# A change to a kernel

A Trainium2 kernel in raw Bass. Each change is traced through the code before it is run; then its result is given, and at the end why.

## The inputs

From the reference program:

~~~python
D_MODEL = 1024
BATCH = 1
SEQ = 128
DEPTH = 2
DEC_BATCH = 1
DEC_SEQ = 256
PAST_LEN = 128
GRID_W = 64
N_MIXERS = 2
N_HGRN_LAYERS = (DEPTH + 1) // 2
N_ATTN_LAYERS = DEPTH // 2
HGRN_HEADS = D_MODEL // 128
HGRN_DK = D_MODEL // HGRN_HEADS
HGRN_DV = D_MODEL // HGRN_HEADS
HGRN_CHUNK = 32
DIFF_HEADS = 8
DIFF_QK_DIM = D_MODEL // (2 * DIFF_HEADS)
DIFF_V_DIM = D_MODEL // DIFF_HEADS
ROPE_THETA = 10000.0
Q_BLOCK = 128
MOE_GROUPS = 4
MOE_EXPERTS_PER_GROUP = 4
MOE_N_EXPERTS = MOE_GROUPS * MOE_EXPERTS_PER_GROUP
MOE_TOP_K = 2
MOE_D_FF = D_MODEL // 2
EPS = 1e-6
kernel_name = "hybrid_hgrn2_diffattn_hmoe_diffusion_step"
~~~

The reference program's inputs, by name, type and shape:

~~~text
x_prompt: float32 [1, 128, 1024]
x_sample: float32 [1, 256, 1024]
c: float32 [1, 1024]
cache_k: float32 [1, 1, 128, 8, 2, 64]
cache_v: float32 [1, 1, 128, 8, 128]
state_hgrn: float32 [1, 1, 2, 8, 128, 128]
c_ctx: float32 [1024]
norm_g: float32 [2, 2, 1024]
w_ada: float32 [2, 1024, 6144]
b_ada: float32 [2, 6144]
hgrn_w_in: float32 [1, 1024, 5120]
hgrn_lb_logits: float32 [1, 2, 1024]
hgrn_onorm_g: float32 [1, 128]
hgrn_w_out: float32 [1, 1024, 1024]
attn_w_qkv: float32 [1, 1024, 3072]
attn_qn_g: float32 [1, 64]
attn_kn_g: float32 [1, 64]
attn_lambda: float32 [1, 4, 64]
attn_subln_g: float32 [1, 128]
attn_w_out: float32 [1, 1024, 1024]
moe_w_group: float32 [2, 1024, 4]
moe_b_group: float32 [2, 4]
moe_w_expert: float32 [2, 1024, 16]
moe_b_expert: float32 [2, 16]
moe_w_gate: float32 [2, 16, 1024, 512]
moe_w_up: float32 [2, 16, 1024, 512]
moe_w_down: float32 [2, 16, 512, 1024]
~~~

## The kernel

This version passes the check below. Parts that the changes do not touch are left out, as marked.

~~~python
from contextlib import ExitStack
import numpy as np
import concourse.bass as bass
from concourse import mybir
ALU = mybir.AluOpType
ACT = mybir.ActivationFunctionType
F32 = mybir.dt.float32
I32 = mybir.dt.int32
U8 = mybir.dt.uint8
X_AXIS = mybir.AxisListType.X
P = 128
D = 1024
KC = D // P
T = 3
TOK = T * P
HEADS = 8
# ... lines 17 to 24 left out
DQK = 64
# ... lines 26 to 34 left out
SIDE = (0, 1, 1)
# ... lines 36 to 38 left out
    at = 0
# ... lines 40 to 55 left out
    half = DQK // 2
# ... lines 57 to 87 left out
def trunk(nc, a, out):
    with ExitStack() as ctx:
# ... lines 90 to 95 left out
        xn = sb("xn", [P, T, D])
        uT = sb("uT", [P, KC, TOK])
# ... lines 98 to 102 left out
        small = sb("small", [P, 32])
# ... lines 104 to 108 left out
        mod = sb("mod", [P, 2, KC, 2])
# ... lines 110 to 118 left out
        bank = [ctx.enter_context(nc.psum_tensor(f"bank{b}", [P, 512], F32)) for b in range(8)]
        def const(name):
            return con[:, CONST[name][0]:CONST[name][1]]
        ident, tri, iota, ones = const("ident"), const("tri"), const("iota"), const("ones")
# ... lines 123 to 135 left out
        signals = dict(
            squares=("squares", 0, 6), squares2=("squares", 3, 6),
            mean_ready=("mean", 0, 7), o_mean=("mean", 3, 7), mean2=("mean", 4, 7),
            root=("root", 0, 7), o_root=("root", 3, 7), root2=("root", 4, 7),
            xn_ready=("xn_ready", 0, 6), xn2_ready=("xn_ready", 3, 6),
            xT_done=("xT_done", 0, 18), oT_done=("xT_done", 6, 18), xT2_done=("xT_done", 12, 18),
# ... lines 142 to 148 stand in the diff
            expert_centred=("expert_centred", 0, 1), expert_exp=("expert_exp", 0, 1), selected=("selected", 0, 1),
            rank_mm=("rank_mm", 0, 1), h_T=("h_T", 0, 6), h_act=("h_act", 0, 6))
        shared = {name: sem(name) for name in sorted({v[0] for v in signals.values()})}
        S = [{k: sem(f"{k}{n}") for k in (
# ... lines 153 to 156 left out
        for n in range(2):
            S[n].update({name: shared[v[0]] for name, v in signals.items()})
        def need(eng, n, name, count):
            _, before, each = signals[name]
            eng.wait_ge(S[n][name], count + before + n * each)
        hg = {k: sem(f"hg_{k}") for k in (
            "states_in", "qzz", "q_ready", "zf_ready", "zb_ready", "v_ready",
# ... lines 164 to 166 left out
        at = {k: sem(f"at_{k}") for k in (
            "cache_in", "proj", "squares", "meansq", "root", "normed", "turned", "qkT", "v_ready",
# ... lines 169 to 172 left out
        uses_before = [[5, 5, 2, 2, 7, 7], [2, 2, 5, 5, 1, 1]]
        full_before = [[80, 80, 32, 32, 304, 304], [32, 32, 80, 80, 16, 16]]
        PARTS = (("moe_w_gate", 0), ("moe_w_up", 0), ("moe_w_gate", 1), ("moe_w_up", 1), ("moe_w_down", 0), ("moe_w_down", 1))
        PART_SLOTS = ((0, 1, 2, 3, 4, 5), (4, 5, 2, 3, 0, 1))
# ... lines 177 to 182 stand in the diff
            return dict(q=t("q", [P, 2, TOK]), ff=t("ff", [P, 2, TOK]), kf=t("kf", [P, 2, TOK]),
                        fb=t("fb", [P, 2, TOK]), kb=t("kb", [P, 2, TOK]), kd=t("kd", [P, TOK]),
                        qaf=t("qaf", [P, TOK]), qab=t("qab", [P, TOK]), tf=t("tf", [P, TOK]), tb=t("tb", [P, TOK]),
                        att=t("att", [P, TOK]), v=t("v", [P, 2, T, P]), kbT=t("kbT", [P, 4, P]),
                        s1=t("s1", [P, 2, P]), sout=t("sout", [P, 2 * HEADS, P]), s0=t("s0", [P, 2 * HEADS, P]),
                        raw=t("raw", [P, 2, 512]), sg=t("sg", [P, 2, 512]))
        def attn_memory(stack):
            def t(name, shape, dt=F32):
                return sb("at_" + name, shape, dt, stack)
            return dict(qT=t("qT", [P, HEADS, T, P]), kT=t("kT", [P, HEADS, 4, P]), v=t("v", [P, T + 1, D]),
                        raw=t("raw", [P, 2, 512]), mod=t("mod", [P, 2, 512]))
        def moe_memory(stack):
            def t(name, shape, dt=F32):
                return sb("moe_" + name, shape, dt, stack)
            return dict(h=t("h", [P, T, D]), lg=t("lg", [P, T, 20]),
# ... lines 198 to 200 left out
                        here=t("here", [P, 2, T]), below=t("below", [P, 2, T]), rowf=t("rowf", [P, 2, T]),
# ... lines 202 to 214 left out
        HG, AT, MOE = mem["hgrn"], mem["attn"], mem["moe0"]
        MOE["diag"] = MOE["own"][:, 0, :].rearrange("p (b n) -> p b n", b=2)
        HG["diag"] = HG["s0"][:, HEADS:2 * HEADS, :].rearrange("p (b h) d -> p b (h d)", b=2)
        AT["sq"] = xn[:, 0, :].rearrange("p (b n) -> p b n", b=2)
        AT["kp"] = xn[:, 1, :].rearrange("p (b n) -> p b n", b=2)
        AT["ck"] = xn[:, 2, :]
        at_tmp = uT[:, :, :].rearrange("p k t -> p (k t)")
# ... lines 222 to 227 left out
        def passes(eng, n):
            eng.wait_ge(S[n]["passes_ready"], 1)
            return eng.value_load(npass[0:1, n:n + 1], min_val=1, max_val=6)
        def expert_passes(eng, n, before, body, after=None):
# ... lines 232 to 247 left out
        def _(sp):
            def ada(n, slot, blk, turn, layer=0):
                if turn > 0:
                    sp.wait_ge(used[layer][slot], turn)
                src = a["w_ada"][n].rearrange("(p k) (b n) -> p k b n", k=KC, b=12)
                sp.dma_start(cols(slot), src[:, :, blk, :]).then_inc(full[layer][slot], 16)
            def block512(n, slot, w, blk, turn):
                sp.wait_ge(used[n][slot], turn)
                src = w.rearrange("(k p) (b n) -> p k b n", p=P, n=512)
                sp.dma_start(cols(slot), src[:, :, blk, :]).then_inc(full[n][slot], 16)
            def head(h, slot, turn):
                if not isinstance(turn, int) or turn > 0:
                    sp.wait_ge(used[0][slot], turn)
                src = a["hgrn_w_in"][0].rearrange("(k p) (f h n) -> p k f h n", p=P, f=5, h=HEADS)
                for f in range(4):
                    sp.dma_start(head_cols(slot)[:, :, f, :], src[:, :, f, h, :]).then_inc(full[0][slot], 16)
            def experts(n):
                def body(i, it, first, last):
                    for at, (slot, (name, e)) in enumerate(zip(PART_SLOTS[n], PARTS)):
# ... lines 267 to 269 left out
            def expert_weights(n, i, it, slot, name, e):
                sp.wait_ge(used[n][slot], it + uses_before[n][slot])
                w = a[name][n, 2 * i + e]
                if name == "moe_w_down":
                    dst, src = down_rows(slot), w.rearrange("(g p j) n -> p g j n", g=2, j=2)
                else:
# ... lines 276 to 287 stand in the diff
            block512(0, 2, a["hgrn_w_in"][0], 8, 1)
            block512(0, 3, a["hgrn_w_in"][0], 9, 1)
            for i in range(3):
                for b in range(2):
                    ada(0, b, 4 + 2 * i + b, i + 1)
                for b in range(2):
                    head(2 * i + 2 + b, 4 + b, i + 1)
            for b in range(2):
                ada(0, b, 10 + b, 4)
            for b in range(EARLY):
                ada(1, 4 + b % 2, b, 4 + b // 2)
# ... lines 299 to 301 left out
            for b, slot in enumerate(QKV_SLOTS):
                sp.wait_ge(used[0][slot], count * PAIRS + uses_before[0][slot])
                src = a["attn_w_qkv"][0].rearrange("(k p) (b n) -> p k b n", p=P, n=512)
                sp.dma_start(cols(slot), src[:, :, b, :]).then_inc(full[1][slot], 16)
            for b in range(2):
                block512(1, OUT_SLOT[1] + b, a["attn_w_out"][0], b, 1)
            for b in range(2):
                ada(1, 2 + b, EARLY + b, 1, 1)
            for slot, (name, e) in zip(PART_SLOTS[1][0:2], PARTS[0:2]):
                expert_weights(1, 0, 0, slot, name, e)
            for b in range(2, 12 - EARLY):
                ada(1, 2 + b % 2, EARLY + b, 1 + b // 2, 1)
            count = experts(1)
            for t in range(T):
                sp.wait_ge(S[1]["added"], count * T + t)
# ... lines 317 to 320 left out
        def _(pe):
            mm = nc.tensor.matmul
            def ada_block(slot, turn, to):
                pe.wait_ge(full[0][slot], 16 * (turn + 1))
                modulation_products(slot, to).then_inc(used[0][slot], 1)
# ... lines 326 to 331 left out
            def turn_rows(raw, b, to):
                for j in range(4):
                    last = nc.tensor.transpose(bank[to][:, j * P:(j + 1) * P], raw[:, b, j * P:(j + 1) * P], ident)
                return last
# ... lines 336 to 360 stand in the diff
                if blk >= 1:
                    pe.wait_ge(hg["next_raw"], blk)
                modulation_products(slot, 0).then_inc(used[0][slot], 1)
            def early_turn(blk):
                pe.wait_ge(hg["next_raw"], blk + 1)
                turn_rows(HG["sg"], blk % 2, (1, 2, 3, 0)[blk]).then_inc(hg["next_T"], 1)
# ... lines 367 to 382 left out
            def late_product(h):
                slot = 2 + h % 2
                pe.wait_ge(full[1][slot], 16 * (h // 2 + 2))
                if h >= 1:
                    need(pe, 1, "mod_raw", h)
                modulation_products(slot, 4).then_inc(used[1][slot], 1)
            def late_turn(h):
                need(pe, 1, "mod_cols", EARLY + h)
                turn_mod(1, EARLY + h, AT["mod"], h % 2, 5, h + 1)
            def gate(n, raw, which, q, to):
                need(pe, n, "diag", 4 * which + q + 1)
                if q >= 1:
                    need(pe, n, "gate_ready", 4 * which + q)
                mm(bank[to][:, :], ones, raw[:, q % 2, :], start=True, stop=True).then_inc(S[n]["gate_mm"], 1)
            def turn_tile(n, done, src, t, banks):
                for part in range(2):
                    for j in range(4):
                        k = 4 * part + j
                        last = nc.tensor.transpose(bank[banks[part]][:, j * P:(j + 1) * P],
                                                   src[:, t, k * P:(k + 1) * P], ident)
                    last.then_inc(S[n][done], 1)
            def out_tile(n, t, half):
# ... lines 405 to 414 left out
                last.then_inc(S[n]["out_mm"], 1)
                if t == T - 1:
                    nc.tensor.drain().then_inc(used[n][slot], 1)
            def logits(n, t):
# ... lines 419 to 423 left out
                last.then_inc(S[n]["logit_mm"], 1)
            def token_rows(n, t):
                for half in range(2):
# ... lines 427 to 432 left out
                    last.then_inc(S[n]["h_T"], 1)
# ... lines 434 to 451 left out
            def experts(n):
# ... lines 453 to 502 left out
                def body(i, it, first, last):
# ... lines 504 to 512 left out
                    if last:
                        pe.wait_ge(s["placed"], at_pass[0] * PLACED + LAST_WEIGHTED)
                        for t in range(T):
                            turned = nc.tensor.transpose(bank[0][:, t * P:(t + 1) * P], m["gw"][:, t, :, :], ident)
                        turned.then_inc(s["last_mm"], 1)
                    gate_up(1, 0, it)
                    if opening:
                        gate(n, m["diag"], 1, 2, 6)
# ... lines 521 to 523 left out
                    if opening:
                        gate(n, m["diag"], 1, 3, 6)
                    pe.wait_ge(s["h_ready"], it * 2 + 2)
                    for e in range(2):
                        for j in range(2):
                            turned = nc.tensor.transpose(
                                bank[4][:, 256 * e + j * P:256 * e + (j + 1) * P],
                                m["hh"][:, e, :].rearrange("p (c two) -> p two c", two=2)[:, j, :], ident)
# ... lines 532 to 549 left out
                        mine.then_inc(s["last_mm"], 1)
                expert_passes(pe, n, before, body, after)
            pe.wait_ge(small_in, 48)
            nc.tensor.transpose(bank[4][:, 0:32], small_rows[:, :], ident[0:32, 0:32])
# ... lines 554 to 560 stand in the diff
                    pe.wait_ge(full[0][4 + b], turn * 64 + 64)
                if part < 6:
                    f = (0, 2, 3)[part // 2]
                    to = bank[part // 2]
                    if part % 2 == 0:
                        pe.wait_ge((hg["q_ready"], hg["zf_ready"], hg["zb_ready"])[part // 2], h)
                    for k in range(4 * (part % 2), 4 * (part % 2) + 4):
                        last = mm(to[:, 0:TOK], w[:, k, f, :], uT[:, k, :], start=(k == 0), stop=(k == KC - 1))
                    if part % 2 == 1:
                        last.then_inc(hg["qzz"], 1)
                else:
                    if part == 6:
                        pe.wait_ge(hg["v_ready"], h)
                    tiles, ks = {6: ((0, 1), range(KC)), 7: ((2,), range(4)), 8: ((2,), range(4, KC))}[part]
                    for t in tiles:
                        for k in ks:
                            last = mm(bank[3][:, t * P:(t + 1) * P], uT[:, k, t * P:(t + 1) * P], w[:, k, 1, :],
                                      start=(k == 0), stop=(k == KC - 1))
                    if part == 8:
                        last.then_inc(used[0][4 + b], 1)
# ... lines 581 to 585 left out
            def blocks3(to, lhs, rhs, size):
                for t in range(T):
                    for g in range(P // size):
                        here = slice(t * P + g * size, t * P + (g + 1) * size)
                        last = mm(to[g * size:(g + 1) * size, here], lhs[:, here], rhs[:, here], start=True, stop=True)
                return last
            def both3(to, kf, qf, kb, qb, half):
                for t in range(T):
                    for lo in range(t * P, t * P + P, 2 * half):
                        left, right = slice(lo, lo + half), slice(lo + half, lo + 2 * half)
# ... lines 596 to 599 left out
            def scan(h, b, turn, following, before):
# ... lines 601 to 629 left out
                need(pe, 0, "mod_cols", h + 4)
                for n, (k, t) in enumerate(((kf, 0), (kb, 0), (kf, 1), (kb, 2))):
                    last = nc.tensor.transpose(bank[6][:, n * P:(n + 1) * P], k[:, t * P:(t + 1) * P], ident)
# ... lines 633 to 636 left out
                pe.wait_ge(hg["v_ready"], h + 1)
                for n, t in enumerate((0, 0, 1, 2)):
# ... lines 639 to 646 left out
                for t, (sf, sbk) in ((1, (HG["s0"][:, h, :], HG["s1"][:, 1, :])),
                                     (2, (HG["s1"][:, 0, :], HG["s0"][:, h + HEADS, :]))):
                    to, here = bank[7][:, t * P:(t + 1) * P], slice(t * P, (t + 1) * P)
                    mm(to, HG["att"][:, here], HG["v"][:, b, t, :], start=True, stop=False)
                    mm(to, HG["qaf"][:, here], sf, start=False, stop=False)
# ... lines 652 to 660 stand in the diff
            for i in range(1, 3):
                scan(i * 2, 0, i, lambda part: proj(i * 2 + 1, 1, i, part), i * 2 - 1)
                scan(i * 2 + 1, 1, i, lambda part: proj(i * 2 + 2, 0, i + 1, part), i * 2)
            scan(6, 0, 3, lambda part: proj(7, 1, 3, part), 5)
            scan(7, 1, 3, early_part, 6)
            turn_mod(0, 11, raw, 1, 6, 12)
            def g_tile(t, half):
# ... lines 668 to 672 left out
                for k in range(KC):
                    last = mm(bank[4 + half][:, :], uT[:, k, t * P:(t + 1) * P], cols(2 + half)[:, k, :],
# ... lines 675 to 678 left out
            need(pe, 1, "mod_cols", EARLY)
            g_tile(0, 0)
            gate(0, HG["diag"], 0, 0, 2)
            g_tile(0, 1)
            gate(0, HG["diag"], 0, 1, 3)
            g_tile(1, 0)
            g_tile(1, 1)
            gate(0, HG["diag"], 0, 2, 2)
            pe.wait_ge(hg["gated"], 2)
            turn_tile(0, "oT_done", xn, 0, (0, 1))
            gate(0, HG["diag"], 0, 3, 3)
# ... lines 690 to 694 left out
            turn_tile(0, "oT_done", xn, 1, (0, 1))
# ... lines 696 to 707 left out
            raw = AT["raw"]
            for t, banks in enumerate(((6, 4), (2, 3), (5, 7))):
                need(pe, 1, "xn_ready", t + 1)
                turn_tile(1, "xT_done", xn, t, banks)
            def turn_heads(m):
                pe.wait_ge(at["normed"], m + 1)
                if m >= 2:
                    pe.wait_ge(at["qkT"], m - 1)
                src = AT["kp"][:, (m // 3) % 2, :] if m >= 6 and m % 3 == 0 else AT["sq"][:, m % 2, :]
# ... lines 717 to 719 left out
            for m, slot in enumerate(QKV_SLOTS):
                pe.wait_ge(full[1][slot], 16)
                for t in range(T):
# ... lines 723 to 726 left out
                    if b >= 2:
                        if b - 2 < 12:
                            pe.wait_ge(at["normed"], b - 1)
                        else:
                            pe.wait_ge(at["v_ready"], b - 2 - 12 + 1)
# ... lines 732 to 734 left out
                    last.then_inc(at["proj"], 1)
# ... lines 736 to 738 left out
            pe.wait_ge(at["v_ready"], 6)
# ... lines 740 to 806 left out
        def _(act):
            A = nc.scalar.activation
            def square(n, name, t):
                A(xn[:, t, :], x[:, t, :], ACT.Square, accum_out=stat[:, 0, t:t + 1]).then_inc(S[n][name], 1)
            def root(n, ready, name, t):
                need(act, n, ready, t + 1)
                A(stat[:, 2, t:t + 1], stat[:, 1, t:t + 1], ACT.Sqrt).then_inc(S[n][name], 1)
            def head_root(n):
                need(act, n, "o_mean", 1)
                A(stat[:, 2, 0:24], stat[:, 1, 0:24], ACT.Sqrt).then_inc(S[n]["o_root"], 1)
            def modulate(n, done, name, t, src):
                need(act, n, done, 2 * t + 1)
                c = SIDE[t]
                for k in range(4):
                    last = A(uT[:, k, t * P:(t + 1) * P], bank[src][:, k * P:(k + 1) * P], ACT.Identity,
                             bias=mod[:, 0, k, c:c + 1], scale=mod[:, 1, k, c:c + 1])
                last.then_inc(S[n][name], 1)
            def raw_out(n, raw, b, to, slot, uses, turned):
                act.wait_ge(used[0][slot], uses)
                if turned is not None:
                    need(act, n, "mod_T", turned)
                A(raw[:, b, :], bank[to][:, :], ACT.Copy).then_inc(S[n]["mod_raw"], 1)
            def gate_out(n, which, q, src):
                c, half = divmod(q, 2)
                need(act, n, "gate_mm", 4 * which + q + 1)
                A(gates[:, c, 512 * half:512 * half + 512], bank[src][:, :], ACT.Copy).then_inc(S[n]["gate_ready"], 1)
            def turned_out(n, t, src):
                need(act, n, "oT_done", 2 * t + 1)
                A(uT[:, 0:4, t * P:(t + 1) * P], bank[src][:, :].rearrange("p (k n) -> p k n", k=4), ACT.Identity,
                  scale=head_gain[:, n:n + 1]).then_inc(S[n]["oT_act"], 1)
            def token_rows(n, t):
                for half in range(2):
                    need(act, n, "h_T", 2 * t + half + 1)
                    src = bank[2 if half == 0 else (0, 6, 0)[t]]
                    A(permuted(t, half), src[:, :].rearrange("p (j q k) -> p j q k", j=4, k=KC), ACT.Copy)\
                        .then_inc(S[n]["h_act"], 1)
            def second_square(n, t):
                need(act, n, "x_updated", 2 * t + 2)
# ... lines 845 to 851 stand in the diff
                second_square(n, 2)
                token_rows(n, 1)
                modulate(n, "xT2_done", "uT2_act", 2, 0)
                token_rows(n, 2)
            def experts(n):
                s, m = S[n], MOE
                need(act, n, "group_centred", 1)
                A(m["t4"][:, 1, :, :], m["t4"][:, 0, :, :], ACT.Exp).then_inc(s["group_exp"], 1)
                need(act, n, "expert_centred", 1)
                A(m["t4"][:, 6, :, :], m["t4"][:, 5, :, :], ACT.Exp).then_inc(s["expert_exp"], 1)
                def rows(it):
                    act.wait_ge(s["gathered"], it * 2 + 1)
                    A(m["xe"][:, 0:4, :], bank[0][:, :], ACT.Copy).then_inc(s["xe_act"], 1)
# ... lines 865 to 868 left out
                def body(i, it, first, last):
                    written = at_pass[0] * WRITES + i
                    opening = first and isinstance(it, int)
                    for e in range(2):
# ... lines 873 to 875 left out
                        if last and e == 1:
                            act.wait_ge(s["last_mm"], at_pass[0] * LAST_MM + 1)
                            A(m["wc"][:, :], bank[0][:, 0:TOK], ACT.Copy).then_inc(s["wc_ready"], 1)
                        up = PART_SLOTS[n][2 * e + 1]
                        act.wait_ge(used[n][up], it + (uses_before[n][up] + 1))
                        A(m["sg"][:, e, :], bank[2 + e][:, 0:256], ACT.Silu).then_inc(s["silu"], 1)
# ... lines 882 to 886 left out
                    A(m["hT"][:, :, :, :].rearrange("p e j n -> p (e j n)"), bank[4][:, :], ACT.Copy)\
# ... lines 888 to 891 left out
                    A(m["oe"][:, 0, :], bank[5][:, :], ACT.Copy).then_inc(s["oe_ready"], 1)
                    for slot in PART_SLOTS[n][4:6]:
                        act.wait_ge(used[n][slot], it + (uses_before[n][slot] + 1))
                    A(m["oe"][:, 1, :], bank[7][:, :], ACT.Copy).then_inc(s["oe_ready"], 1)
# ... lines 896 to 906 left out
            A(c_sig[:, :, :], c_raw[:, :, :], ACT.Sigmoid).then_inc(c_sigmoid, 1)
            act.wait_ge(x_in, 32)
            for t in range(T):
# ... lines 910 to 920 stand in the diff
                    act.wait_ge(hg["o_done"], heads_done)
                A(HG["q"][:, b, :], bank[0][:, 0:TOK], ACT.Copy).then_inc(hg["q_ready"], 1)
                act.wait_ge(hg["qzz"], h * 3 + 2)
                A(HG["ff"][:, b, :], bank[1][:, 0:TOK], ACT.Sigmoid)
                A(HG["kf"][:, b, :], bank[1][:, 0:TOK], ACT.Sigmoid, scale=-1.0).then_inc(hg["zf_ready"], 1)
                act.wait_ge(hg["qzz"], h * 3 + 3)
                A(HG["fb"][:, b, :], bank[2][:, 0:TOK], ACT.Sigmoid)
                A(HG["kb"][:, b, :], bank[2][:, 0:TOK], ACT.Sigmoid, scale=-1.0).then_inc(hg["zb_ready"], 1)
            def rest_out(h, b, turn):
                act.wait_ge(hg["kbT"], h + 1)
                A(HG["kbT"][:, :, :], bank[6][:, :], ACT.Copy).then_inc(hg["kbT_ready"], 1)
                raw_out(0, HG["raw"], b, 6, b, turn + 2, h + 3)
            def early_raw(blk):
                act.wait_ge(used[0][4 + blk % 2], 5 + blk // 2)
                if blk >= 2:
                    act.wait_ge(hg["next_T"], blk - 1)
                A(HG["sg"][:, blk % 2, :], bank[0][:, :], ACT.Copy).then_inc(hg["next_raw"], 1)
            def late_raw(h):
# ... lines 939 to 941 left out
                A(AT["mod"][:, h % 2, :], bank[4][:, :], ACT.Copy).then_inc(S[1]["mod_raw"], 1)
# ... lines 943 to 950 left out
            for blk in range(EARLY):
                early_raw(blk)
# ... lines 953 to 956 left out
            def silu_g(m):
# ... lines 958 to 962 left out
                A(HG["sg"][:, m % 2, :], bank[4 + m % 2][:, :], ACT.Silu).then_inc(hg["silu_g"], 1)
# ... lines 964 to 981 left out
            raw = AT["raw"]
            for t in range(2):
                act.wait_ge(S[0]["added"], count * T + t)
                square(1, "squares", t)
            root(1, "mean_ready", "root", 0)
            root(1, "mean_ready", "root", 1)
            act.wait_ge(S[0]["added"], count * T + 2)
# ... lines 989 to 995 stand in the diff
            act.dma_start(AT["ck"], a["cache_k"][0, 0].rearrange("p h c d -> p (h c d)")).then_inc(at["cache_in"], 16)
            for b in range(18):
                act.wait_ge(at["proj"], b + 1)
                if b < 12:
                    if b >= 2:
                        act.wait_ge(at["turned"], b - 1)
                    A(AT["sq"][:, b % 2, :], bank[b % 2][:, :], ACT.Square).then_inc(at["squares"], 1)
                    act.wait_ge(at["meansq"], b + 1)
                    A(stat[:, 2, 0:8], stat[:, 1, 0:8], ACT.Sqrt).then_inc(at["root"], 1)
# ... lines 1005 to 1010 stand in the diff
                    half, t = divmod(rest, T)
                    act.wait_ge(at["turned"], m + 1)
# ... lines 1013 to 1022 stand in the diff
                  ACT.Copy).then_inc(at["ckT_ready"], 1)
            act.wait_ge(at["lam_sum"], 1)
            A(lam[:, 2:4], lam[:, 0:2], ACT.Exp).then_inc(at["lam_exp"], 1)
            units = [(h, t) for h in range(HEADS) for t in range(T)]
            def turned_probs(u):
# ... lines 1028 to 1031 left out
                A(AT["aT"][:, u % 2, 0:n], bank[6][:, 0:n], ACT.Copy).then_inc(at["aT_ready"], 1)
            def head_squares(u):
# ... lines 1034 to 1037 left out
                A(AT["raw"][:, u // 4 % 2, P * (u % 4):P * (u % 4 + 1)], xn[:, t, h * P:(h + 1) * P], ACT.Square,
                  accum_out=ssq[:, 8 * t + h:8 * t + h + 1]).then_inc(at["ssq"], 1)
            for u, (h, t) in enumerate(units):
# ... lines 1041 to 1044 left out
                for c in range(2):
                    last = A(AT["probs"][:, u % 2, c, 0:n], bank[2 * (u % 2) + c][:, 0:n], ACT.Exp,
                             bias=stat[:, 0, 4 * (u % 2) + c:4 * (u % 2) + c + 1], scale=DQK ** -0.5,
# ... lines 1048 to 1072 left out
        def _(dve):
            v = nc.vector
            own = Chain(dve, own_dve[0])
            def mean(n, ready, name, t):
                need(dve, n, ready, t + 1)
                v.tensor_scalar(stat[:, 1, t:t + 1], stat[:, 0, t:t + 1], 1.0 / D, EPS, ALU.mult, ALU.add)\
                    .then_inc(S[n][name], 1)
            def normalise(n, root, name, t):
                need(dve, n, root, t + 1)
                own(v.reciprocal(stat[:, 0, 8 + t:9 + t], stat[:, 2, t:t + 1]))
                v.tensor_scalar(xn[:, t, :], x[:, t, :], stat[:, 0, 8 + t:9 + t], None, ALU.mult).then_inc(S[n][name], 1)
            def block_columns(n, blk, to, count):
                need(dve, n, "mod_T", count)
                turned_columns(n, blk, to)
            def turned_columns(n, blk, to):
                bias = bias_col[:, 48 * n + 4 * blk:48 * n + 4 * blk + 4].unsqueeze(2).broadcast_to([P, 4, 2])
                parts_of = bank[to][:, :].rearrange("p (j g r) -> p j r g", j=4, g=4)[:, :, 0:2, :]
# ... lines 1090 to 1101 stand in the diff
                    need(dve, n, "gate_mm", 4 * which + q - 1)
                v.tensor_tensor(raw[:, q % 2, :].rearrange("p (j m) -> p j m", j=4),
                                ident.unsqueeze(1).broadcast_to([P, 4, P]),
                                parts[n][:, part, 4 * half:4 * half + 4, c].unsqueeze(2).broadcast_to([P, 4, P]),
                                ALU.mult).then_inc(S[n]["diag"], 1)
            def modulate(n, done, name, t, src):
                need(dve, n, done, 2 * t + 2)
                c = SIDE[t]
                for k in range(4, KC):
                    last = v.tensor_scalar(uT[:, k, t * P:(t + 1) * P], bank[src][:, (k - 4) * P:(k - 3) * P],
                                           mod[:, 1, k, c:c + 1], mod[:, 0, k, c:c + 1], ALU.mult, ALU.add)
                last.then_inc(S[n][name], 1)
            def turned_out(n, t, src):
                need(dve, n, "oT_done", 2 * t + 2)
                v.tensor_scalar(uT[:, 4:KC, t * P:(t + 1) * P], bank[src][:, :].rearrange("p (k n) -> p k n", k=4),
                                head_gain[:, n:n + 1], None, ALU.mult).then_inc(S[n]["oT_dve"], 1)
            def update_x(n, tmp, t, half):
                m = 2 * t + half
                here = slice(512 * half, 512 * half + 512)
# ... lines 1121 to 1124 left out
                own(v.tensor_tensor(tmp[:, half, :], bank[4 + half][:, :], gates[:, SIDE[t], here], ALU.mult))
                v.tensor_tensor(x[:, t, here], x[:, t, here], tmp[:, half, :], ALU.add).then_inc(S[n]["x_updated"], 1)
# ... lines 1127 to 1129 left out
            def second_norm_end(n, tmp):
                update_x(n, tmp, 2, 0)
                modulate(n, "xT2_done", "uT2_dve", 1, 7)
                update_x(n, tmp, 2, 1)
                second_norm(n, 2)
                modulate(n, "xT2_done", "uT2_dve", 2, 1)
            def head_mean(n, sums):
                v.tensor_scalar(stat[:, 1, 0:24], sums, 1.0 / P, EPS, ALU.mult, ALU.add).then_inc(S[n]["o_mean"], 1)
            def head_norm(n, tmp):
                for t in range(T):
                    own(v.tensor_tensor(tmp, xn[:, t, :], xn[:, t, :], ALU.mult))
# ... lines 1141 to 1153 left out
            def experts(n):
# ... lines 1155 to 1236 left out
                    own(v.tensor_scalar(flat["here"], flat["first_row"], float(2 * WRITES * SLOTS), None, ALU.is_lt))
# ... lines 1238 to 1251 left out
                    then(v.tensor_scalar(flat["here"], flat["rank"], 0.0, None, ALU.is_ge))
                    then(v.tensor_scalar(flat["below"], flat["rank"], float(SLOTS), None, ALU.is_lt))
                    then(v.tensor_tensor(flat["here"], flat["here"], flat["below"], ALU.mult))
# ... lines 1255 to 1298 left out
                def after(p):
                    for t in range(T):
                        c = 0 if t == 0 else 1
                        own_row, other = m["own"][:, t, :], xn[:, t, :]
# ... lines 1303 to 1305 left out
                        v.scalar_tensor_tensor(other, other, m["hw"][:, 1, t:t + 1], own_row, ALU.mult, ALU.add)\
# ... lines 1307 to 1309 left out
                    for t in range(T):
                        c = 0 if t == 0 else 1
                        dve.wait_ge(s["last_mm"], p * LAST_MM + (t + 2))
                        for half in range(2):
                            here = slice(512 * half, 512 * half + 512)
                            gated = v.tensor_tensor(m["own"][:, t, here], bank[LAST_BANKS[t][half]][:, :], gates[:, c, here],
# ... lines 1316 to 1319 left out
                        v.tensor_tensor(x[:, t, :], x[:, t, :], m["own"][:, t, :], ALU.add).then_inc(s["added"], 1)
# ... lines 1321 to 1327 left out
            own(v.tensor_copy(small[:, :], bank[4][:, 0:32]))
            own(v.tensor_copy(bias_col[:, :], bank[4][:, 32:128]))
            for t in range(T):
# ... lines 1331 to 1342 stand in the diff
                return v.copy_predicated(HG["att"][:, :].rearrange("p (t n) -> p t n", t=T), mask,
                                         src[:, 0:TOK].rearrange("p (t n) -> p t n", t=T))
            def scan(h, b, turn, before):
# ... lines 1346 to 1349 left out
                v.tensor_copy(HG["v"][:, b, :, :], bank[3][:, 0:TOK].rearrange("p (t n) -> p t n", t=T)).then_inc(hg["v_ready"], 1)
# ... lines 1351 to 1358 left out
                if before is not None:
                    block_columns(0, before + 4, 6, before + 5)
                take(bank[4], 2 * LEVELS).then_inc(hg["free_f"], 1)
                for n in range(LEVELS):
                    half, blocks = 1 << n, TOK >> (n + 1)
# ... lines 1364 to 1373 left out
                    v.tensor_tensor(qv[:, :, 1, :], qv[:, :, 1, :],
                                    pair[:, :, 0].unsqueeze(2).broadcast_to([P, blocks, half]), ALU.mult)
                    v.tensor_tensor(kv[:, :, 0, :], kv[:, :, 0, :],
                                    pair[:, :, 1].unsqueeze(2).broadcast_to([P, blocks, half]), ALU.mult)\
# ... lines 1378 to 1394 left out
                v.scalar_tensor_tensor(HG["s1"][:, 1, :], HG["s0"][:, h + HEADS, :], HG["tb"][:, 380:381],
                                       bank[6][:, 3 * P:4 * P], ALU.mult, ALU.add).then_inc(hg["states"], 1)
# ... lines 1397 to 1407 left out
            for blk in range(EARLY):
                dve.wait_ge(hg["next_T"], blk + 1)
                turned_columns(1, blk, (1, 2, 3, 0)[blk])
            block_columns(0, 11, 6, 12)
            dve.wait_ge(hg["o_out"], 8)
            need(dve, 0, "mod_cols", 12)
            gate_diagonal(0, HG["diag"], 2, 0, 0)
            gate_diagonal(0, HG["diag"], 2, 0, 1)
# ... lines 1416 to 1418 left out
            def gated(m):
                t, half = divmod(m, 2)
                here = xn[:, t, 512 * half:512 * half + 512]
                dve.wait_ge(hg["silu_g"], m + 1)
                v.tensor_tensor(here, here, HG["sg"][:, half, :], ALU.mult).then_inc(hg["gated"], 1)
            gated(0)
            gated(1)
            gate_diagonal(0, HG["diag"], 2, 0, 2)
            gate_diagonal(0, HG["diag"], 2, 0, 3)
# ... lines 1428 to 1433 left out
            columns(0, 1, 3, 12)
            dve.wait_ge(hg["gated"], 6)
            update_x(0, HG["sg"], 0, 0)
            update_x(0, HG["sg"], 0, 1)
            turned_out(0, 2, 1)
# ... lines 1439 to 1458 stand in the diff
            l4 = lam_in[:, :, :].rearrange("p (n two) d -> p n two d", two=2)
            own(v.tensor_tensor(lt, l4[:, :, 0, :], l4[:, :, 1, :], ALU.mult))
            v.tensor_reduce(lam[:, 0:2], lt, X_AXIS, ALU.add).then_inc(at["lam_sum"], 1)
# ... lines 1462 to 1465 left out
            for b in range(12):
# ... lines 1467 to 1469 left out
                stage = AT["kp"][:, half, :] if part == 1 and t == 0 else sq
                dve.wait_ge(at["squares"], b + 1)
                own(v.tensor_reduce(stat[:, 0, 0:groups], by_group(sq), X_AXIS, ALU.add))
                v.tensor_scalar(stat[:, 1, 0:groups], stat[:, 0, 0:groups], 1.0 / DQK, EPS, ALU.mult, ALU.add)\
# ... lines 1474 to 1476 left out
                own(v.tensor_tensor(by_group(stage), by_group(bank[b % 2][:, :]),
                                    stat[:, 0, 8:8 + groups].unsqueeze(2).broadcast_to([P, groups, DQK]), ALU.mult))
                last = v.tensor_tensor(by_group(stage), by_group(stage),
                                       qkn_g[:, part, :].unsqueeze(1).broadcast_to([P, groups, DQK]), ALU.mult)
                if t > 0:
# ... lines 1482 to 1486 left out
                    for r in range(2):
                        for h in range(2):
                            last = v.tensor_tensor(rv[:, :, r, h, :], sv[:, :, r, 1 - h, :],
                                                   sin[:, r, h, :].unsqueeze(1).broadcast_to([P, groups, 16]), ALU.mult)
                    own(last)
                    own(v.tensor_tensor(by_group(stage), by_group(stage),
                                        rope[:, t - 1, 0, :].unsqueeze(1).broadcast_to([P, groups, DQK]), ALU.mult))
                    last = v.tensor_tensor(stage, stage, rt, ALU.add)
                last.then_inc(at["normed"], 1)
            dve.wait_ge(at["normed"], 12)
            dve.wait_ge(at["lam_exp"], 1)
            own(v.tensor_tensor(lam[:, 4:5], lam[:, 2:3], lam[:, 3:4], ALU.subtract))
            own(v.tensor_scalar(lam[:, 5:6], lam[:, 4:5], LAM_INIT, -1.0, ALU.add, ALU.mult))
# ... lines 1500 to 1509 left out
            def difference(u):
# ... lines 1511 to 1521 left out
                v.scalar_tensor_tensor(AT["a"][:, u % 2, 0:n], probs[:, 1, :], stat[:, 2, 18 + e:19 + e], probs[:, 0, :],
                                       ALU.mult, ALU.add).then_inc(at["diff"], 1)
            def attended(u):
                h, t = units[u]
                e = 4 * (u % 2)
# ... lines 1527 to 1539 stand in the diff
                    block_columns(1, EARLY + u // 3 - 1, 5, u // 3)
            attended(len(units) - 1)
            block_columns(1, 11, 5, HEADS)
            need(dve, 1, "mod_cols", 12)
            gate_diagonal(1, AT["mod"], 2, 0, 0)
            gate_diagonal(1, AT["mod"], 2, 0, 1)
            columns(1, 1, 3, 12)
# ... lines 1547 to 1552 left out
            gate_diagonal(1, AT["mod"], 2, 0, 2)
            gate_diagonal(1, AT["mod"], 2, 0, 3)
            update_x(1, AT["raw"], 0, 0)
            turned_out(1, 2, 1)
            update_x(1, AT["raw"], 0, 1)
            second_norm(1, 0)
            update_x(1, AT["raw"], 1, 0)
            update_x(1, AT["raw"], 1, 1)
            modulate(1, "xT2_done", "uT2_dve", 0, 1)
            second_norm(1, 1)
            second_norm_end(1, AT["raw"])
            experts(1)
        @block.gpsimd
        def _(pool):
            g = nc.gpsimd
            def scan(h, b):
# ... lines 1569 to 1571 left out
                g.tensor_tensor(HG["kd"][:, :], HG["kf"][:, b, :], kb, ALU.add).then_inc(hg["kd"], 1)
                g.tensor_tensor(HG["qab"][:, :], q, fb, ALU.mult).then_inc(hg["qa_b"], 1)
                tot, lo = fb, 0
                for n in range(LEVELS):
                    half, blocks = 1 << n, TOK >> (n + 1)
# ... lines 1577 to 1605 left out
            def experts(n):
                s, m = S[n], MOE
                table = expert_rows[n].rearrange("e c d -> (e c) d")
                def collect(p):
# ... lines 1610 to 1617 left out
                    for t in range(T):
                        pool.wait_ge(s["placed"], p * PLACED + (LAST_WEIGHTED + 3 * t + 3))
                        g.tensor_tensor(x[:, t, :], x[:, t, :], xn[:, t, :], ALU.add).then_inc(s["row_added"], 1)
# ... lines 1621 to 1652 left out
~~~

## The check

Each version is built for the chip and then run in the instruction-level simulator with its race detector on. The run must end, and the outputs must be finite and agree with the reference within bounds. A version can fail by a data race, a semaphore race, a deadlock, NaN or inf, wrong values, a read of memory that it has not written, or a refusal by the build. The simulator fills memory that was never written with NaN and refuses most reads of bytes that still belong to an earlier tile. The race detector takes semaphore waits and drains, with what follows from them, as order. Queue order serves between TensorE's matmuls and transposes, except in the row-tile case below; on another engine it does not order a compute instruction's write after an earlier compute instruction's read, whatever the distance. It also counts as data races, when nothing orders them, two engines on one PSUM bank and 32-partition quadrant, reads included; two matmuls from different row tiles of one tiling mode into one bank and quadrant; and two Pool instructions in which different Q7 cores both read or both write the same 16 partitions, the cores being counted from each operand's start partition. A wait on an engine's compute instruction covers its earlier compute instructions. Most reads of SBUF or PSUM bytes last written under another tensor's name are refused, padding included.

## Change 1, to the kernel above

~~~diff
--- before.py
+++ after.py
@@ -142,7 +142,7 @@
             uT_act=("uT_act", 0, 9), oT_act=("uT_act", 3, 9), uT2_act=("uT_act", 6, 9),
             uT_dve=("uT_dve", 0, 9), oT_dve=("uT_dve", 3, 9), uT2_dve=("uT_dve", 6, 9),
             mod_raw=("mod_raw", 0, 12), mod_T=("mod_T", 0, 12),
-            mod_cols=("mod_cols", 0, 12), mod_ready=("mod_ready", 0, 2), diag=("diag", 0, 8),
+            mod_cols=("mod_cols", 0, 12), mod_ready=("mod_ready", 0, 3), diag=("diag", 0, 8),
             gate_mm=("gate_mm", 0, 8), gate_ready=("gate_ready", 0, 8), out_mm=("out_mm", 0, 6),
             x_updated=("x_updated", 0, 6), logit_mm=("logit_mm", 0, 3),
             group_centred=("group_centred", 0, 1), group_exp=("group_exp", 0, 1),
@@ -177,6 +177,7 @@
         OUT_SLOT = (4, 0)
         QKV_SLOTS = (0, 1, 2, 3, 4, 5)
         EARLY = 4
+        FIRST_BLOCKS = (0, 2, 1, 3)
         def hgrn_memory(stack):
             def t(name, shape, dt=F32):
                 return sb("hg_" + name, shape, dt, stack)
@@ -276,12 +277,13 @@
                     dst, src = cols(slot), w.rearrange("(p k) n -> p k n", k=KC)
                 sp.dma_start(dst, src).then_inc(full[n][slot], 16)
             x_rows = x[:, :, :]
-            ada(0, 0, 0, 0)
             sp.dma_start(x_rows[:, 0, :], a["x_prompt"][0]).then_inc(x_in, 16)
             sp.dma_start(x_rows[:, 1:3, :], a["x_sample"][0].rearrange("(t p) d -> p t d", p=P)).then_inc(x_in, 16)
-            for blk in range(1, 4):
-                ada(0, blk, blk, 0)
+            ada(0, 0, 0, 0)
+            ada(0, 2, 2, 0)
             head(0, 4, 0)
+            ada(0, 1, 1, 0)
+            ada(0, 3, 3, 0)
             sp.dma_start(masks[:, :, :].rearrange("p n t -> p (n t)"), a["const_mask"]).then_inc(mask_in, 16)
             sp.dma_start(HG["s0"][:, :, :], a["state_hgrn"][0, 0].rearrange("n h p v -> p (n h) v")).then_inc(hg["states_in"], 16)
             head(1, 5, 0)
@@ -336,25 +338,21 @@
             def turn_mod(n, blk, raw, b, to, count):
                 need(pe, n, "mod_raw", count)
                 turn_rows(raw, b, to).then_inc(S[n]["mod_T"], 1)
-            def first_modulation(raw):
-                ada_block(0, 0, 0)
-                ada_block(1, 0, 1)
-                first_turn(0, raw)
-                need(pe, 0, "xn_ready", 1)
-                turn_tile(0, "xT_done", xn, 0, (4, 5))
-                ada_block(2, 0, 2)
-                first_turn(1, raw)
-                need(pe, 0, "xn_ready", 2)
-                turn_tile(0, "xT_done", xn, 1, (0, 1))
-                ada_block(3, 0, 3)
-                first_turn(2, raw)
-                first_turn(3, raw)
-                need(pe, 0, "xn_ready", 3)
-                turn_tile(0, "xT_done", xn, 2, (2, 3))
-            def first_turn(blk, raw):
-                if blk >= 2:
-                    need(pe, 0, "mod_cols", blk - 1)
-                turn_mod(0, blk, raw, blk % 2, 6 + blk % 2, blk + 1)
+            def first_block(at, raw):
+                if at >= 1:
+                    need(pe, 0, "mod_raw", at)
+                ada_block(FIRST_BLOCKS[at], 0, 6)
+            def first_turn(at, raw):
+                if at >= 1:
+                    need(pe, 0, "mod_cols", at)
+                turn_mod(0, None, raw, at % 2, 7, at + 1)
+            def first_features(half):
+                for t in range(T):
+                    need(pe, 0, "xn_ready", t + 1)
+                    for j in range(4):
+                        k = 4 * half + j
+                        last = nc.tensor.transpose(bank[3 + t][:, j * P:(j + 1) * P], xn[:, t, k * P:(k + 1) * P], ident)
+                    last.then_inc(S[0]["xT_done"], 1)
             def early_product(blk):
                 slot = 4 + blk % 2
                 pe.wait_ge(full[0][slot], 256 + 16 * (blk // 2 + 1))
@@ -554,7 +552,14 @@
             nc.tensor.transpose(bank[4][:, 32:128], bias_rows[:, :], ident[0:96, 0:96]).then_inc(small_T, 1)
             pe.wait_ge(c_ready, 1)
             raw = HG["raw"]
-            first_modulation(raw)
+            first_block(0, raw)
+            first_turn(0, raw)
+            first_block(1, raw)
+            first_features(0)
+            first_turn(1, raw)
+            need(pe, 0, "uT_act", 1)
+            need(pe, 0, "uT_dve", 1)
+            first_features(1)
             def proj(h, b, turn, part):
                 w = head_cols(4 + b)
                 if part == 0:
@@ -652,9 +657,16 @@
                     last = mm(to, HG["qab"][:, here], sbk, start=False, stop=True)
                 last.then_inc(hg["o_done"], 1)
                 ada_block(b, turn + 1, 6)
+            proj(0, 0, 0, 0)
+            proj(0, 0, 0, 2)
+            first_block(2, raw)
+            first_turn(2, raw)
+            first_block(3, raw)
+            first_turn(3, raw)
+            proj(0, 0, 0, 4)
             need(pe, 0, "uT_act", T)
             need(pe, 0, "uT_dve", T)
-            for part in range(9):
+            for part in (1, 3, 5, 6, 7, 8):
                 proj(0, 0, 0, part)
             scan(0, 0, 0, lambda part: proj(1, 1, 0, part), None)
             scan(1, 1, 0, lambda part: proj(2, 0, 1, part), 0)
@@ -845,7 +857,7 @@
                 square(n, "squares2", t)
                 root(n, "mean2", "root2", t)
             def second_norm_end(n):
-                need(act, n, "mod_ready", 2)
+                need(act, n, "mod_ready", 3)
                 modulate(n, "xT2_done", "uT2_act", 0, 0)
                 modulate(n, "xT2_done", "uT2_act", 1, 6)
                 token_rows(n, 0)
@@ -910,11 +922,16 @@
                 square(0, "squares", t)
             for t in range(T):
                 root(0, "mean_ready", "root", t)
-            for blk in range(4):
-                raw_out(0, HG["raw"], blk % 2, blk, blk, 1, blk - 1 if blk >= 2 else None)
-            need(act, 0, "mod_ready", 1)
-            for t, src in enumerate((4, 0, 2)):
-                modulate(0, "xT_done", "uT_act", t, src)
+            for half in range(2):
+                for at_block in (2 * half, 2 * half + 1):
+                    raw_out(0, HG["raw"], at_block % 2, 6, FIRST_BLOCKS[at_block], 1, at_block - 1 if at_block >= 2 else None)
+                need(act, 0, "mod_ready", half + 1)
+                need(act, 0, "xT_done", T * half + 1)
+                for j in range(4):
+                    k = 4 * half + j
+                    last = A(uT[:, k, 0:P], bank[3][:, j * P:(j + 1) * P], ACT.Identity,
+                             bias=mod[:, 0, k, 0:1], scale=mod[:, 1, k, 0:1])
+                last.then_inc(S[0]["uT_act"], half + 1)
             def head_out(h, b, heads_done):
                 act.wait_ge(hg["qzz"], h * 3 + 1)
                 if heads_done is not None:
@@ -989,7 +1006,7 @@
             square(1, "squares", 2)
             act.dma_start(AT["v"][:, T, :], a["cache_v"][0, 0].rearrange("p h d -> p (h d)")).then_inc(at["cache_in"], 16)
             root(1, "mean_ready", "root", 2)
-            need(act, 1, "mod_ready", 1)
+            need(act, 1, "mod_ready", 2)
             for t, src in enumerate((6, 2, 5)):
                 modulate(1, "xT_done", "uT_act", t, src)
             need(act, 1, "xT_done", 6)
@@ -1005,6 +1022,9 @@
                 else:
                     half, t = divmod(b - 12, T)
                     A(AT["v"][:, t, 512 * half:512 * half + 512], bank[b % 2][:, :], ACT.Copy).then_inc(at["v_ready"], 1)
+                if b == 16:
+                    act.wait_ge(at["v_ready"], 4)
+                    act.dma_start(out["new_v"][0, 0].rearrange("p h d -> p (h d)"), AT["v"][:, 0, :]).then_inc(at["out"], 16)
                 if 1 <= b <= 12:
                     m = b - 1
                     part, rest = divmod(m, 6)
@@ -1013,10 +1033,10 @@
                     dst = AT["qT"] if part == 0 else AT["kT"]
                     A(dst[:, 4 * half:4 * half + 4, t, :], bank[6 + m % 2][:, :].rearrange("p (j n) -> p j n", j=4),
                       ACT.Copy).then_inc(at["qkT"], 1)
-            act.wait_ge(at["v_ready"], 6)
-            act.dma_start(out["new_v"][0, 0].rearrange("p h d -> p (h d)"), AT["v"][:, 0, :]).then_inc(at["out"], 16)
-            act.dma_start(out["new_k"][0, 0].rearrange("p h c d -> p (h c d)"),
-                          AT["kp"][:, :, :].rearrange("p b n -> p (b n)")).then_inc(at["out"], 16)
+                if b == 10:
+                    act.wait_ge(at["normed"], 10)
+                    act.dma_start(out["new_k"][0, 0].rearrange("p h c d -> p (h c d)"),
+                                  AT["kp"][:, :, :].rearrange("p b n -> p (b n)")).then_inc(at["out"], 16)
             for half in range(2):
                 act.wait_ge(at["ckT"], half + 1)
                 A(AT["kT"][:, 4 * half:4 * half + 4, T, :], bank[6 + half][:, :].rearrange("p (j n) -> p j n", j=4),
@@ -1090,12 +1110,12 @@
                 own(v.tensor_reduce(adaln[:, n, blk, :, :], parts_of, X_AXIS, ALU.add))
                 v.tensor_tensor(adaln[:, n, blk, :, :], adaln[:, n, blk, :, :], bias, ALU.add).then_inc(S[n]["mod_cols"], 1)
             parts = [adaln[:, n, :, :, :].rearrange("p (a b) j c -> p a (b j) c", b=2) for n in range(2)]
-            def columns(n, norm, first_part, blocks):
+            def columns(n, norm, first_part, blocks, steps=1):
                 need(dve, n, "mod_cols", blocks)
                 g = small[:, 16 * n + 8 * norm:16 * n + 8 * norm + 8].unsqueeze(2).broadcast_to([P, KC, 2])
                 v.tensor_copy(mod[:, 0, :, :], parts[n][:, first_part, :, :])
                 v.scalar_tensor_tensor(mod[:, 1, :, :], parts[n][:, first_part + 1, :, :], 1.0, g, ALU.add, ALU.mult)\
-                    .then_inc(S[n]["mod_ready"], 1)
+                    .then_inc(S[n]["mod_ready"], steps)
             def gate_diagonal(n, raw, part, which, q):
                 c, half = divmod(q, 2)
                 if q >= 2:
@@ -1331,12 +1351,23 @@
                 mean(0, "squares", "mean_ready", t)
             for t in range(T):
                 normalise(0, "root", "xn_ready", t)
-            for blk in range(4):
-                block_columns(0, blk, 6 + blk % 2, blk + 1)
-            columns(0, 0, 0, 4)
-            need(dve, 0, "mod_ready", 1)
-            for t, src in enumerate((5, 1, 3)):
-                modulate(0, "xT_done", "uT_dve", t, src)
+            for half in range(2):
+                for at_block in (2 * half, 2 * half + 1):
+                    block_columns(0, FIRST_BLOCKS[at_block], 7, at_block + 1)
+                here = slice(4 * half, 4 * half + 4)
+                need(dve, 0, "mod_cols", 2 * half + 2)
+                v.tensor_copy(mod[:, 0, here, :], parts[0][:, 0, here, :])
+                v.scalar_tensor_tensor(mod[:, 1, here, :], parts[0][:, 1, here, :], 1.0,
+                                       small[:, here].unsqueeze(2).broadcast_to([P, 4, 2]), ALU.add, ALU.mult)\
+                    .then_inc(S[0]["mod_ready"], 1)
+                need(dve, 0, "mod_ready", half + 1)
+                need(dve, 0, "xT_done", T * half + T)
+                for t in (1, 2):
+                    for j in range(4):
+                        k = 4 * half + j
+                        last = v.tensor_scalar(uT[:, k, t * P:(t + 1) * P], bank[3 + t][:, j * P:(j + 1) * P],
+                                               mod[:, 1, k, 1:2], mod[:, 0, k, 1:2], ALU.mult, ALU.add)
+                last.then_inc(S[0]["uT_dve"], half + 1)
             dve.wait_ge(mask_in, 16)
             def take(src, m):
                 mask = masks[:, m, :].unsqueeze(1).broadcast_to([P, T, P])
@@ -1439,20 +1470,20 @@
             second_norm(0, 0)
             update_x(0, HG["sg"], 1, 0)
             update_x(0, HG["sg"], 1, 1)
-            need(dve, 0, "mod_ready", 2)
+            need(dve, 0, "mod_ready", 3)
             modulate(0, "xT2_done", "uT2_dve", 0, 1)
             second_norm(0, 1)
             second_norm_end(0, HG["sg"])
             experts(0)
             own = Chain(dve, own_dve[1])
-            columns(1, 0, 0, 4)
+            columns(1, 0, 0, 4, 2)
             mean(1, "squares", "mean_ready", 0)
             mean(1, "squares", "mean_ready", 1)
             normalise(1, "root", "xn_ready", 0)
             normalise(1, "root", "xn_ready", 1)
             mean(1, "squares", "mean_ready", 2)
             normalise(1, "root", "xn_ready", 2)
-            need(dve, 1, "mod_ready", 1)
+            need(dve, 1, "mod_ready", 2)
             for t, src in enumerate((4, 3, 7)):
                 modulate(1, "xT_done", "uT_dve", t, src)
             lt = AT["rt"][:, 0:2 * DQK].rearrange("p (n d) -> p n d", n=2)
@@ -1527,13 +1558,14 @@
                 dve.wait_ge(at["av"], u + 1)
                 v.tensor_scalar(xn[:, t, h * P:(h + 1) * P], bank[7][:, 0:P], stat[:, 2, 16 + e:17 + e], None,
                                 ALU.mult).then_inc(at["o_out"], 1)
-            dve.wait_ge(at["out"], 32)
             dve.wait_ge(at["ckT_ready"], 2)
             maxima(0)
             for u in range(len(units)):
                 if u + 1 < len(units):
                     maxima(u + 1)
                 difference(u)
+                if u == 2:
+                    dve.wait_ge(at["out"], 32)
                 if u >= 1:
                     attended(u - 1)
                 if u >= 1 and u % 3 == 0:
~~~

### Trace

1. Hunks in order.
 - `signals`: `mod_ready` goes from 2 to 3 counts per layer.
 - `FIRST_BLOCKS=(0,2,1,3)` is new.
 - SP: x loads first, then ada slots 0, 2, head 0 into slot 4, then slots 1, 3.
 - PE: `first_modulation` is replaced by `first_block` (bank 6), `first_turn` (bank 7), `first_features` (banks 3, 4, 5, six `xT_done`).
 - PE: call order changes, with proj(0) parts 0, 2, 4 started early.
 - ACT: `second_norm_end` waits for 3; the first modulation runs in halves, `uT_act` rising by 1 then 2.
 - ACT layer 1: `mod_ready` 2; new_v and new_k DMAs move inside the 18-trip loop.
 - DVE: `columns` gets `steps`; first modulation in halves; layer waits 3 and 2; `at["out"]` wait moves to u==2.

2. `mod_ready` counts. Layer 0: the halves give 1 and 2, `columns(0, 1, 3, 12)` gives 3, and `need(dve, 0, "mod_ready", 3)` matches. Layer 1 has base 3: `columns(1, 0, 0, 4, 2)` gives 5 and `need(..., 1, ..., 2)` waits for 5; `columns(1, 1, 3, 12)` gives 6 and `second_norm_end` waits for 3+3=6. Does DVE in layer 1 read `mod` too early? No printed wait follows that `columns`, but `update_x` has `own(...)` waits on later DVE instructions before `modulate(1, "xT2_done", ...)`, and such a wait covers the earlier write. All totals agree.

3. SP. Turn 0 has no wait; each slot still gets one ada, and `full[0][4]` still gets four DMAs, 64. `ada_block(FIRST_BLOCKS[at], 0, 6)` waits for 16 on slots 0, 2, 1, 3 and raises that slot's `used` to 1, as `block512(0, 2, ..., 1)` expects. Slot numbers equal block numbers, so the contents match.

4. Bank 6 and `raw`. at=0: products, `used[0][0]`=1, ACT copies to raw 0, `mod_raw`=1. at=1: PE waits for `mod_raw` 1, then writes bank 6 again; ACT waits for `used[0][2]`>=1 and fills raw 1. at=2: PE waits for `mod_raw` 2; ACT waits for `mod_T` 1, so the turn that read raw 0 is done. at=3: `mod_raw` 3, and `mod_T` 2 for raw 1. The bank is never written while ACT reads it. ACT reads the whole bank, as it read the untouched banks 0 to 3 before, so the product helper covers bank 6 equally.

5. Bank 7. `first_turn(at)` waits for `mod_cols` at and `mod_raw` at+1; DVE reads after `mod_T` at+1. `mod_cols` is raised by the bias add, which follows the `own` reduce that read the bank. `None` as `blk` is unused in `turn_mod`. Closed.

6. Banks 3, 4, 5. Bank 4 held the small transposes; DVE copies them out before `normalise`, and PE needs `xn_ready` 2 before writing bank 4. Half 0 raises `xT_done` to 3; ACT waits for 1 and reads bank 3, DVE waits for 3 and reads banks 4 and 5. PE then waits for `uT_act` 1 and `uT_dve` 1 before half 1 overwrites all three. Half 1 raises 4, 5, 6; ACT waits for 4 and DVE for 6. The readers use different banks from each other.

7. Features. Blocks 0 and 2 are part 0 and part 1, columns 0:4; blocks 1 and 3 are columns 4:8. `small[:, here]` is the n=0, norm=0 gain. DVE waits for `mod_cols` 2, then 4; the wait on its `mod_ready` covers the `tensor_copy` as well. Half 1 writes `mod` columns 4:8 while ACT may read 0:4, disjoint. t=0 uses c=0 on ACT, t=1, 2 use c=1 on DVE, as `SIDE` says.

8. Early projection. Parts 0, 2, 4 read `uT` k 0..3, ready by the waits in step 6, and write banks 0, 1, 2, which nothing uses before them. Part 0 carries the weight wait for 64. Does splitting the group break accumulation? Products go to bank 6, turns to bank 7; the Trainium skill's PSUM page says a first matmul clears bits only in its own bank, so k=0..3 in bank 0 survive until part 1 adds k=4..7. Those k need `uT_act` 3 (1+2) and `uT_dve` 3, waited for directly before. Part 6 writes bank 3 and the scan uses banks 4 and 5 after the same waits; `uT_dve` 3 also follows all four bank 7 reads, and `need(pe, 0, "mod_cols", h + 4)` covers bank 6.

9. Is there a cycle? PE reaches turn 1 after `first_features(0)`, which needs only `xn_ready`, issued before any block columns. ACT finishes raw 0 and 1, DVE columns 1 and 2, `mod_ready` 1, `uT` half 0. PE continues through blocks 2 and 3; ACT and DVE are already waiting for exactly these in order. `qzz` 1 comes from part 1, after half 1. No cycle.

10. Increments of 2 on compute instructions. The Trainium skill's overview lists compute semaphores as incrementing by 1. Could that refuse it? `then_inc` takes a count, and the printed lines show no check on it. A residual doubt; the order is unambiguous, because each target is met by one sequence from one engine.

11. new_k. DVE writes `kp` at b=6 (half 0) and b=9 (half 1), t=0, without rope. After b=9 `normed` is 10, the count ACT waits for at trip 10, where it has already seen `meansq` 11, so no stall cycle. Later trips stage in `sq`.

12. new_v. Tile 0 is copied at b=12 and b=15, `v_ready` 1 and 4. At trip 16 ACT waits for 4, so both halves are complete. The removed wait for 6 guarded only this DMA on ACT; PE keeps its own `pe.wait_ge(at["v_ready"], 6)`.

13. The moved out wait. `xn[:, 1, :]` is next overwritten by `attended(1)` (h=0, t=1), called at trip u=2 after `dve.wait_ge(at["out"], 32)`. `attended(0)` at u=1 writes `xn[:, 0, ...]`, the `sq` tile, not `kp`. `difference(0..2)` writes `AT["a"]`; its alias line is left out, but `xn` fills with outputs head by head, so it cannot hold that live buffer. The wait for 32 needs both DMAs whatever their order. Nothing rewrites `AT["v"]` tile 0 before.

14. Weighing. The riskiest new access is the half 1 transposes over banks 3 to 5, closed by `need(pe, 0, "uT_act", 1)` and `need(pe, 0, "uT_dve", 1)`; next is `attended(1)` over `kp`, closed by the u==2 wait. The only open doubt is the increment by 2. The forecast is that the version passes.

Verdict before the run: it passes the check (chance of passing: 88 in 100).

### Result

The version passed the check. It also gave the right result on a Trainium2 chip.

## Why change 1 passed

A near version failed with a data race:

~~~text
PsumBankConflict: PSUM bank conflict (core 0): DVE READ(bank3) and the earlier Activation READ(bank3) both use PSUM bank 3, partitions 0-31, and nothing orders them: the earlier instruction is Activation instruction #15 and engine DVE is only synchronized with Activation instructions through #14.
Prior Instruction I-5707 : ACT Activation wait:S[xT_done]>=3 out=[dt.float32@uT_set:[[3072, 128], [1, 128]]] in=[dt.float32@bank3_set:[[512, 128], [1, 128]], dt.float32@mod_set:[[32, 128], [1, 1]], dt.float32@mod_set+16:[[32, 128], [1, 1]], 0] func=ActivationFunctionType.Identity 
[cut]
~~~

From that version to this one:

~~~diff
--- before.py
+++ after.py
@@ -927,11 +927,9 @@
                     raw_out(0, HG["raw"], at_block % 2, 6, FIRST_BLOCKS[at_block], 1, at_block - 1 if at_block >= 2 else None)
                 need(act, 0, "mod_ready", half + 1)
-                need(act, 0, "xT_done", T * half + T)
-                for t in range(T):
-                    c = SIDE[t]
-                    for j in range(2):
-                        k = 4 * half + j
-                        last = A(uT[:, k, t * P:(t + 1) * P], bank[3 + t][:, j * P:(j + 1) * P], ACT.Identity,
-                                 bias=mod[:, 0, k, c:c + 1], scale=mod[:, 1, k, c:c + 1])
+                need(act, 0, "xT_done", T * half + 1)
+                for j in range(4):
+                    k = 4 * half + j
+                    last = A(uT[:, k, 0:P], bank[3][:, j * P:(j + 1) * P], ACT.Identity,
+                             bias=mod[:, 0, k, 0:1], scale=mod[:, 1, k, 0:1])
                 last.then_inc(S[0]["uT_act"], half + 1)
             def head_out(h, b, heads_done):
@@ -1365,10 +1363,9 @@
                 need(dve, 0, "mod_ready", half + 1)
                 need(dve, 0, "xT_done", T * half + T)
-                for t in range(T):
-                    c = SIDE[t]
-                    for j in range(2, 4):
+                for t in (1, 2):
+                    for j in range(4):
                         k = 4 * half + j
                         last = v.tensor_scalar(uT[:, k, t * P:(t + 1) * P], bank[3 + t][:, j * P:(j + 1) * P],
-                                               mod[:, 1, k, c:c + 1], mod[:, 0, k, c:c + 1], ALU.mult, ALU.add)
+                                               mod[:, 1, k, 1:2], mod[:, 0, k, 1:2], ALU.mult, ALU.add)
                 last.then_inc(S[0]["uT_dve"], half + 1)
             dve.wait_ge(mask_in, 16)
~~~

The likeliest break is ACT and DVE reading the feature banks together, with no wait between the two engines at that point. Here ACT reads `bank[3]` only, for t=0, and DVE reads `bank[3 + t]` under `for t in (1, 2)`, so banks 4 and 5. The reads never share a bank.

The near version had both engines loop over all of `range(T)`, ACT taking j 0 to 1 and DVE j 2 to 3 of the same banks, both after `T * half + T`. Its message names the pair: a DVE read of bank 3 against Activation I-5707, waiting `S[xT_done]>=3`, both in partitions 0-31. Disjoint columns did not help. The rule is stated in the check and the message. The Trainium skill's PSUM page agrees: two engines on one bank and quadrant collide, ScalarE read with VectorE read included.

PE refills banks 3 to 5 only after `need(pe, 0, "uT_act", 1)` and `need(pe, 0, "uT_dve", 1)`. Removing those waits is not run.

The trace in hindsight. The forecast was right. Step 6 decided it: bank 3 to ACT, banks 4 and 5 to DVE, "different banks from each other". Step 14 ranked the half 1 refill as riskiest, though the near version failed on the readers that step 6 closes. Recounted: `mod_ready` 3, 5, 6; `xT_done` 3 then 6; `uT_act` and `uT_dve` 1+2=3; `normed` 10 after b=9; `v_ready` 4 after b=15. Step 13 infers where `AT["a"]` lies without its left-out line, and step 8 names the scan's bank 5 from left-out lines. The pass settles step 10's doubt: an increment of 2 builds, passes the check and gave the right result on the chip.

To carry over. When PSUM evacuation is shared between ScalarE and VectorE, list the banks each engine reads between ordering waits: splitting by whole bank is safe, while splitting one bank's columns in the same partitions collides even when both only read.
